# A change to a kernel

A Trainium2 kernel in raw Bass. Each change is traced through the code before it is run; then its result is given, and at the end why.

## The inputs

From the reference program:

~~~python
D_MODEL = 1024
BATCH = 1
SEQ = 512
DEPTH = 1
DEC_BATCH = 8
DEC_SEQ = 16
PAST_LEN = 512
CHUNK = 64
Q_BLOCK = 128
HEAD_DIM = 64
A_HEADS = 8
A_KV_HEADS = 2
A_REP = A_HEADS // A_KV_HEADS
IDX_HEADS = 4
IDX_DIM = 64
TOPK_MAX = 256
B_HEADS = 8
N_BRANCH = 2
ROPE_THETA = 10000.0
N_EXPERTS = 16
N_GROUPS = 4
EXP_PER_GROUP = N_EXPERTS // N_GROUPS
TOP_K = 2
D_EXPERT = 512
RMS_EPS = 1e-6
A_WIDTH = A_HEADS * HEAD_DIM
B_WIDTH = B_HEADS * HEAD_DIM
IN_SIZES = (A_WIDTH, A_KV_HEADS * HEAD_DIM, A_KV_HEADS * HEAD_DIM, IDX_HEADS * IDX_DIM, IDX_DIM,
            IDX_HEADS, B_WIDTH, B_WIDTH, B_WIDTH, N_BRANCH * D_MODEL)
N_IN = sum(IN_SIZES)
kernel_name = "hybrid_dsa_stickbreak_moe_stream_step"
_drawn_inputs = setup_inputs
def setup_inputs(seed: int = 0) -> dict:
    key = jax.random.key(seed)
    ks = jax.random.split(key, 24)
    def nrm(k, shape, scale):
        return jax.random.normal(k, shape, jnp.float32) * scale
    return {
        "x_prompt": nrm(ks[0], (BATCH, SEQ, D_MODEL), 1.0),
        "x_sample": nrm(ks[1], (DEC_BATCH, DEC_SEQ, D_MODEL), 1.0),
        "cache_a_k": nrm(ks[2], (DEPTH, DEC_BATCH, PAST_LEN, A_KV_HEADS, HEAD_DIM), 1.0),
        "cache_a_v": nrm(ks[3], (DEPTH, DEC_BATCH, PAST_LEN, A_KV_HEADS, HEAD_DIM), 1.0),
        "cache_idx_k": nrm(ks[4], (DEPTH, DEC_BATCH, PAST_LEN, IDX_DIM), 1.0),
        "cache_b_k": nrm(ks[5], (DEPTH, DEC_BATCH, PAST_LEN, B_HEADS, HEAD_DIM), 1.0),
        "cache_b_v": nrm(ks[6], (DEPTH, DEC_BATCH, PAST_LEN, B_HEADS, HEAD_DIM), 1.0),
        "c_prompt": nrm(ks[7], (BATCH, D_MODEL), 1.0),
        "c_sample": nrm(ks[8], (DEC_BATCH, D_MODEL), 1.0),
        "norm1_g": 1.0 + nrm(ks[9], (DEPTH, D_MODEL), 0.02),
        "norm2_g": 1.0 + nrm(ks[10], (DEPTH, D_MODEL), 0.02),
        "w_ada": nrm(ks[11], (DEPTH, D_MODEL, 6 * D_MODEL), 0.5 * D_MODEL ** -0.5),
        "b_ada": nrm(ks[12], (DEPTH, 6 * D_MODEL), 0.01),
        "w_in": nrm(ks[13], (DEPTH, D_MODEL, N_IN), D_MODEL ** -0.5),
        "qn_g": 1.0 + nrm(ks[14], (DEPTH, HEAD_DIM), 0.02),
        "kn_g": 1.0 + nrm(ks[15], (DEPTH, HEAD_DIM), 0.02),
        "w_branch_a": nrm(ks[16], (DEPTH, A_WIDTH, D_MODEL), A_WIDTH ** -0.5),
        "w_branch_b": nrm(ks[17], (DEPTH, B_WIDTH, D_MODEL), B_WIDTH ** -0.5),
        "w_out": nrm(ks[18], (DEPTH, D_MODEL, D_MODEL), D_MODEL ** -0.5),
        "w_router": nrm(ks[19], (D_MODEL, N_EXPERTS), D_MODEL ** -0.5),
        "b_router": nrm(ks[20], (N_EXPERTS,), 0.01),
        "w_exp_gate": nrm(ks[21], (DEPTH, N_EXPERTS, D_MODEL, D_EXPERT), D_MODEL ** -0.5),
        "w_exp_up": nrm(ks[22], (DEPTH, N_EXPERTS, D_MODEL, D_EXPERT), D_MODEL ** -0.5),
        "w_exp_down": nrm(ks[23], (DEPTH, N_EXPERTS, D_EXPERT, D_MODEL), D_EXPERT ** -0.5),
    }
def setup_inputs(seed=0):
    import zlib
    import numpy as np
    out = dict(_drawn_inputs(seed))
    spreads = {}
    factors = {'norm1_g': 2.948, 'qn_g': 8.0, 'kn_g': 3.014}
    for name, (base, spread) in spreads.items():
        noise = np.random.default_rng([zlib.crc32(name.encode()), seed]).standard_normal(out[name].shape)
        drawn = base * np.exp(spread * noise) if base else spread * noise
        out[name] = __import__('jax').numpy.asarray(drawn.astype(out[name].dtype))
    for name, factor in factors.items():
        out[name] = (out[name] * factor).astype(out[name].dtype)
    return out
~~~

## The kernel

This version passes the check below. Parts that the changes do not touch are left out, as marked.

~~~python
from contextlib import ExitStack
import numpy as np
import concourse.bass as bass
from concourse import mybir
F32 = mybir.dt.float32
BF16 = mybir.dt.bfloat16
I32 = mybir.dt.int32
U32 = mybir.dt.uint32
ALU = mybir.AluOpType
ACT = mybir.ActivationFunctionType
X = mybir.AxisListType.X
P = 128
D = 1024
KD = D // P
SEQ = 512
DEC_B, DEC_S, PAST = 8, 16, 512
NT = SEQ // P + DEC_B * DEC_S // P
TOK = NT * P
SMP = NT - 1
HD = 64
# ... lines 21 to 24 left out
NE, NG, EPG = 16, 4, 4
# ... lines 26 to 35 left out
OUT_OF_REACH = -3.0e38
# ... lines 37 to 44 stand in the diff
SLAB = 4096
# ... lines 46 to 51 left out
O_OA = O_VA + 640
# ... lines 53 to 59 stand in the diff
O_ST = O_MB + 960
O_TMP = O_ST + 180
N_TMP = 9830
MEM = O_TMP + N_TMP
def host_constants():
    i = np.arange(P)
    ident = np.eye(P, dtype=np.float32)
    neg_tri = -(i[:, None] >= i[None, :]).astype(np.float32)
    neg_ones = -np.ones((P, P), np.float32)
    own = (i[:, None] // DEC_S) == (i[None, :] // DEC_S)
    own_batch = np.where(own, 0.0, OUT_OF_REACH).astype(np.float32)
# ... lines 71 to 89 stand in the diff
    cb[:, 256:384] = np.where((i[None, :] // CHUNK) <= (i[:, None] // CHUNK), 0.0, -BIG)
# ... lines 91 to 107 left out
def build(nc, a, o, scratch):
    ctx = ExitStack()
    with ctx:
        def sem(name):
            return ctx.enter_context(nc.semaphore(name))
        mem = ctx.enter_context(nc.sbuf_tensor("mem", [P, MEM], F32))
        ps = ctx.enter_context(nc.psum_tensor("ps", [P, 8 * 512], F32))
        def view(at, n, pat=None, **dims):
            v = mem[:, at:at + n]
            return v if pat is None else v.rearrange(pat, **dims)
        def bview(at, n, pat=None, **dims):
# ... lines 119 to 144 left out
        ident = view(O_CF, 128)
# ... lines 146 to 151 left out
        eps = view(O_CF + 544 + UNITS, 1)
# ... lines 153 to 162 stand in the diff
        before_b = bview(O_CB + 192, 128)
        ones_b = bview(O_CB + 256, 128)
        pick_b = bview(O_CB + 320, 1024, "p (b n) -> p b n", b=DEC_B)
# ... lines 166 to 169 left out
        st = O_ST
# ... lines 171 to 234 left out
        rt = O_TMP + 4096
# ... lines 236 to 260 left out
        in_job_w = view(O_TMP + 7168 + 5 * P + 15 * UNITS, 10 * UNITS, "p (c j) -> p c j", j=UNITS)
# ... lines 262 to 294 stand in the diff
            return ps[:, 512 * i:512 * i + n]
        xp = a["x_prompt"].rearrange("b s d -> (b s) d")
# ... lines 297 to 304 stand in the diff
        def out_rows(name, t):
# ... lines 306 to 309 left out
        def slab_moves(s, n):
# ... lines 311 to 329 left out
            if s[0] in ("ak", "av"):
                v = f.rearrange("p (b c n) -> p b c n", b=DEC_B, c=4)
                src = a["cache_a_k" if s[0] == "ak" else "cache_a_v"][0].rearrange("b (c p) h d -> b p c (h d)", p=P)
# ... lines 333 to 459 left out
        def result(eng, key):
            eng.wait_ge(full[place[key][0]], nfull[key])
            return bank(place[key][0])
        def was_read(eng, key):
            eng.wait_ge(free[place[key][0]], place[key][1] + 1)
# ... lines 465 to 474 stand in the diff
        ro_st = (ro_st0, ro_st1)
        act_did, dve_did, pool_did = sem("act_did"), sem("dve_did"), sem("pool_did")
        (rows_zero, m9_first, modT_ready, hT_act, hT_dve) = (
            sem(n) for n in "rows_zero m9_first modT_ready hT_act hT_dve".split())
        (s9_ready, s9T_ready, m9_raw, m9_ready, h_sums, h_ready, sq_ready, ss10_ready,
         rms10_ready, ro_ready, qibd_ready, relu_used, kbt_ready, vb_ready, mask_ready) = (
            sem(n) for n in "s9_ready s9T_ready m9_raw m9_ready h_sums h_ready sq_ready ss10_ready "
                            "rms10_ready ro_ready qibd_ready relu_used "
                            " kbt_ready vb_ready mask_ready".split())
        (qabd_ready, nmax_ready, exp_ready, prob_ready, pT_act, pT_dve, av_done) = (
            sem(n) for n in " qabd_ready nmax_ready exp_ready prob_ready pT_act pT_dve av_done".split())
        (qbbd_ready, z_full, l_ready, sp_ready, cum_full, att_ready, kcT_act, kcT_dve, bv_done, ob_ready, ob_full,
         zq_full, zq_ready) = (
            sem(n) for n in "qbbd_ready z_full l_ready sp_ready cum_full att_ready kcT_act kcT_dve bv_done ob_ready "
                            "ob_full zq_full zq_ready".split())
        (sg_ready, gb_ready, merged, merge_read, x1_ready, sum2_ready, h2_ready, h2T_ready, e_in, e_out,
         sel_ready, jobs_ready, slots_ready, wo_done) = (
# ... lines 492 to 499 stand in the diff
        gx_ld = [sem(f"gate_half_loaded{g}") for g in range(2)]
# ... lines 501 to 513 stand in the diff
                self.eng, self.s, self.n = eng, s, 0
# ... lines 515 to 517 left out
            def settle(self):
                self.eng.wait_ge(self.s, self.n)
        def two_banks(sl):
            return ps[:, 512 * sl:512 * sl + 1024].rearrange("p (g n) -> p g n", g=2)
        def bcast(v, shape, axis):
            return v.unsqueeze(axis).broadcast_to(shape)
# ... lines 524 to 541 left out
        def _(sp):
# ... lines 543 to 545 left out
            for n, s in enumerate(slabs):
                if n >= NSLAB:
                    sp.wait_ge(slab_used, n - NSLAB + 1)
                for dst, src in slab_moves(s, n):
                    sp.dma_start(dst, src).then_inc(slab_ld[n % NSLAB], 16)
                if s == ("b", XB - 1):
                    sp.wait_ge(av_done, NA)
                    for w, n_ in enumerate(("cache_b_k", "cache_b_v")):
                        sp.dma_start(xb[w], a[n_][0, XB].rearrange("(c p) h d -> p c (h d)", p=P)).then_inc(xb_ld, 16)
                if n == NSLAB + 1:
                    sp.dma_start(view(O_CB, NCB // 2), a["const_b"]).then_inc(cb_ld, 16)
                if s == ("brb",):
                    sp.wait_ge(bv_done, NB)
                    sp.wait_ge(rows_st, 160)
                    for g in range(2):
# ... lines 561 to 567 stand in the diff
                expert_part(0, w)
            expert_part(1, 0)
            sp.wait_ge(wo_done, 1)
# ... lines 571 to 573 left out
            sp.wait_ge(e_in, 1)
            expert_part(2, 1)
# ... lines 576 to 589 stand in the diff
            g = nc.gpsimd
            for n_, at in (("b_ada", 0), ("norm1_g", 48), ("norm2_g", 56)):
                row = a[n_].rearrange("a (r n) -> (a r) n", n=P)
                pool.dma_start(rows_t[at:at + row.shape[0]], row).then_inc(rows_ld, 16)
            pool.wait_ge(rows_zero, 1)
            for i, n_ in enumerate(("qn_g", "kn_g")):
                pool.dma_start(rows_t[64 + i:65 + i, 0:HD], a[n_]).then_inc(rows_ld, 16)
            pool.wait_ge(slab_ld[1], 16)
            pool.dma_start(rot, a["rotary"]).then_inc(rot_ld, 16)
            def second_scale(i):
# ... lines 600 to 603 left out
                g.tensor_tensor(m, m, g9[:, i - 8, :], ALU.mult).then_inc(m9_ready, 1)
            g.memset(zeros, 0.0).then_inc(zeros_ready, 1)
            for t in range(NT):
# ... lines 607 to 613 stand in the diff
                pool.dma_start(out_rows("av", t), va[:, t, :]).then_inc(rows_st, 16)
# ... lines 615 to 619 left out
            for j in range(4):
                pool.dma_start(dst[j], m9[32 * j:32 * j + NCOND, 0:4, :]).then_inc(mod_st, 16)
# ... lines 622 to 636 left out
            for i in range(16):
# ... lines 638 to 642 left out
                g.tensor_tensor(mergedT[:, m, 320 * h:320 * h + 320], gb[i % 2][0], gb[i % 2][1],
                                ALU.add).then_inc(merged, 1)
# ... lines 645 to 651 stand in the diff
            for t in range(NT):
                pool.wait_ge(h2_ready, 2 * t + 2)
                pool.dma_start(h2d[P * t:P * t + P, :], h2[t % 2]).then_inc(h2_st[t % 2], 16)
            for t in range(NT):
                pool.dma_start(yd[P * t:P * t + P, :], x1[:, t, :]).then_inc(x1_st, 16)
            pool.wait_ge(slots_ready, 1)
            pool.wait_ge(h2_st[0], 48)
            pool.wait_ge(h2_st[1], 32)
# ... lines 660 to 707 stand in the diff
            pool.wait_ge(kb_st[0], 48)
            pool.wait_ge(kb_st[1], 32)
        @block.scalar
        def _(act):
# ... lines 712 to 779 left out
            for m in range(4):
                for h in range(2):
                    r = result(act, ("qb", m, h))
                    read(("qb", m, h), s.activation(qbT[:, m, 320 * h:320 * h + 320], r[:, 0:320], ACT.Copy,
                                                    scale=HD ** -0.5))
# ... lines 785 to 789 left out
            for j in range(4):
                r = result(act, ("idxT", j))
# ... lines 792 to 798 stand in the diff
# ... lines 799 to 926 left out
            for t in range(NT + 1):
# ... lines 928 to 944 left out
                if t < NT:
# ... lines 946 to 948 left out
                    s.activation(rstd2[:, t:t + 1], ssum2[:, t:t + 1], ACT.Sqrt, scale=1.0 / D, bias=eps).then_inc(sum2_ready, 1)
# ... lines 950 to 952 left out
            act.wait_ge(entries_ready, 1)
            s.activation(at_pos, at_pos_b, ACT.Copy).then_inc(at_pos_ready, 1)
            act.wait_ge(unit_w_ready, 1)
# ... lines 956 to 976 stand in the diff
            v = nc.vector
            def step(ins):
                own(ins)
                own.settle()
# ... lines 981 to 1005 left out
            for half in range(2):
# ... lines 1007 to 1020 left out
                wide = [P, 4, DEC_B, DEC_S]
# ... lines 1022 to 1029 left out
            for t in range(NT):
                x_ = tok[:, t, 0:960].rearrange("p (h d) -> p h d", d=HD)
# ... lines 1032 to 1053 left out
            for h in range(IH):
                for par in range(2):
                    src = featT[HD * (h % 2):HD * (h % 2) + HD, 5 + h // 2, SEQ:TOK].rearrange(
# ... lines 1057 to 1123 left out
            def sample_query(n):
# ... lines 1125 to 1128 left out
                if n < 8:
                    dst = qa_bd[hs, :, HD * h + DEC_S * k:HD * h + DEC_S * k + DEC_S]
                    src = featT[hs, k, SEQ:TOK]
                else:
                    dst, src = qb_bd[hs, :, k, DEC_S * h:DEC_S * h + DEC_S], qbT[hs, k, SEQ:TOK]
# ... lines 1134 to 1291 left out
            lg, aff, bi, ing, bm, oh1, oh2, pr, sb, t1, t2 = (R3[k] for k in "lg aff bi ing bm oh1 oh2 pr sb t1 t2".split())
# ... lines 1293 to 1297 left out
            dve.wait_ge(e_out, 100)
# ... lines 1299 to 1307 stand in the diff
            own(v.tensor_tensor(R4["s"], b4[:, :, :, 2], b4[:, :, :, 3], ALU.min))
# ... lines 1309 to 1337 left out
            dve.wait_ge(h2_st[0], 48)
# ... lines 1339 to 1356 stand in the diff
            for i, oh in enumerate((oh1, oh2)):
                step(v.tensor_tensor(t2, sb, oh, ALU.mult))
                step(v.tensor_reduce(slotf[:, :, i], t2, X, ALU.add))
            entries, wide = slotf.rearrange("p t i -> p (t i)"), [P, 2 * NT, UNITS]
# ... lines 1361 to 1364 left out
            for i in range(2):
                own(v.tensor_tensor(in_job[:, :, i, :], in_job[:, :, 2, :], bcast(entry_part[i], wide, 2), ALU.mult))
# ... lines 1367 to 1385 stand in the diff
                own(v.tensor_tensor(ew[:, :, i], aw[i], rden, ALU.mult))
            own.settle()
# ... lines 1388 to 1400 stand in the diff
            v.tensor_copy(unit_w[:, 0:UNITS], r[:, 0:UNITS]).then_inc(unit_w_ready, 1)
# ... lines 1402 to 1425 stand in the diff
            def slab_wait(s):
# ... lines 1427 to 1433 left out
            def turn4(dst, blocks):
                for k, b in enumerate(blocks):
                    last = tr(dst[:, P * k:P * k + P], b, ident)
                return last
# ... lines 1438 to 1444 left out
            def ada(i, used=1):
                n = slab_wait(("ada", i))
                b = may_fill(("ada", i))
                for k in range(KD + 1):
                    for j in range(4):
                        w, x_ = ((s9T[:, k, :], slab_k[n][:, k, P * j:P * j + P]) if k < KD else
# ... lines 1451 to 1885 left out
            pe.wait_ge(jobs_ready, 1)
            def hold(sm, val):
# ... lines 1888 to 1936 stand in the diff
def _out_shapes():
    p, s = (1, 1, SEQ), (1, DEC_B, DEC_S)
# ... lines 1939 to 1942 left out
def kernel(**inputs):
    import concourse.bacc as bacc
    from concourse.bass_utils import run_bass_kernel_spmd
# ... lines 1946 to 1951 stand in the diff
        a[name] = nc.dram_tensor(f"in_{name}", arr.shape, mybir.dt.from_np(arr.dtype), kind="ExternalInput").ap()
    shapes = _out_shapes()
# ... lines 1954 to 1960 stand in the diff
    return (y[0:SEQ].reshape(1, SEQ, D), y[SEQ:TOK].reshape(DEC_B, DEC_S, D)) + \
        tuple(r.results[0][f"out_{i}"] for i in range(2, len(shapes)))
~~~

## The check

Each version is built for the chip and then run in the instruction-level simulator with its race detector on. The run must end, and the outputs must be finite and agree with the reference within bounds. A version can fail by a data race, a semaphore race, a deadlock, NaN or inf, wrong values, a read of memory that it has not written, or a refusal by the build. The simulator fills memory that was never written with NaN and refuses most reads of bytes that still belong to an earlier tile.

## Change 1, to the kernel above

~~~diff
--- before.py
+++ after.py
@@ -37,8 +37,13 @@
 TAKEN = -3.39e38
 TAKEN_BELOW = -3.2e38
 COL = dict(qa=0, kvq=512, kiwi=1024, qb=1092, kb=1604, vb=2116, gl=2628)
-UNIT = 64
-UNITS = NE + 2 * TOK // UNIT
+UNIT = 32
+NQ = P // UNIT
+UNITS = 2 * NE + 36
+PAIRS = UNITS // 2
+MOST = TOK // UNIT
+QUART = D // NQ
+ORDER = [EPG * (e % NG) + e // NG for e in range(NE)]
 HALF = D // 2
 NCOND = 1 + DEC_B
 EXP_LN_SET = 6
@@ -53,7 +58,7 @@
 O_OB = O_OA + 2560
 O_H = O_OB + 2560
 O_CF = O_H + 5120
-NCF = 5 * 128 + 16 + 16 + 2 * UNITS + 4 * NT + 4 + 16
+NCF = 5 * 128 + 16 + 16 + UNITS + 4 * NT + MOST + 4 + 16
 O_CB = O_CF + NCF
 NCB = 5 * 128 + 2 * 8 * 128
 O_MB = O_CB + NCB // 2
@@ -71,19 +76,21 @@
     cf = np.zeros((P, NCF), np.float32)
     cf[:, 0:512] = np.concatenate([ident, neg_tri, neg_ones, own_batch], 1)
     cf[:, 512:528] = np.arange(16)
-    cf[:, 528:544] = np.arange(16) // EPG
+    cf[:, 528:544] = np.arange(16) % NG
     cf[:, 544:544 + UNITS] = np.arange(UNITS)
     cf[:, 544 + UNITS] = EPS
     c = 545 + UNITS
     token = np.repeat(np.arange(TOK).reshape(NT, P).T, 2, axis=1)
-    cf[:, c:c + 2 * NT] = 128 * (token // 64)
-    cf[:, c + 2 * NT:c + 4 * NT] = 2 * (token % 64)
+    cf[:, c:c + 2 * NT] = 64 * NQ * (token // 64)
+    cf[:, c + 2 * NT:c + 4 * NT] = NQ * (token % 64)
     c += 4 * NT
-    cf[:, c:c + UNITS] = UNIT * (1 + np.arange(UNITS))
-    cf[:, c + UNITS] = 2 * (TOK + i % UNIT)
-    cf[:, c + UNITS + 1:c + UNITS + 1 + P] = np.arange(P) % UNIT
-    cf[:, c + UNITS + 1 + P] = i // UNIT
-    cf[:, c + UNITS + 2 + P:c + UNITS + 18 + P] = (i[:, None] % 32) == np.arange(16)
+    cf[:, c:c + MOST] = UNIT * (1 + np.arange(MOST))
+    c += MOST
+    for j in range(2):
+        cf[:, c + j] = NQ * (TOK + UNIT * j + i % UNIT)
+    cf[:, c + 2:c + 2 + P] = np.arange(P) % UNIT
+    cf[:, c + 2 + P] = i // UNIT
+    cf[:, c + 3 + P:c + 19 + P] = (i[:, None] % 32) == np.arange(16)
     cb = np.zeros((P, NCB), np.float32)
     cb[:, 0:128] = ident
     cb[:, 128:256] = np.where(i[:, None] < i[None, :], 0.0, -BIG)
@@ -153,10 +160,13 @@
         at = O_CF + 545 + UNITS
         entry_part = [view(at + 2 * NT * i, 2 * NT) for i in range(2)]
         at += 4 * NT
-        job_end, spare_row = view(at, UNITS), view(at + UNITS, 1)
-        iota_p = view(at + UNITS + 1, P)
-        row_half = view(at + UNITS + 1 + P, 1)
-        sum_groups = view(at + UNITS + 2 + P, 16)
+        job_end = view(at, MOST)
+        at += MOST
+        spare_row = [view(at + j, 1) for j in range(2)]
+        iota_p = view(at + 2, P)
+        row_quart = view(at + 2 + P, 1)
+        sum_groups = view(at + 3 + P, 16)
+        assert at + 19 + P == O_CB
         ident_b = bview(O_CB, 128)
         later_b = bview(O_CB + 64, 128)
         chunk_b = bview(O_CB + 128, 128)
@@ -262,33 +272,34 @@
         assert 7168 + 5 * P + 25 * UNITS <= N_TMP
         dest, slot_token = view(O_TMP + 1280, UNITS), view(O_TMP + 1280 + UNITS, UNITS)
         cond_f, cond_i = view(O_TMP + 1280 + 2 * UNITS, UNITS), view(O_TMP + 1280 + 3 * UNITS, UNITS).bitcast(I32)
-        g2_rows = view(O_TMP + 2048, HALF)
-        yw = view(O_TMP + 2688, HALF)
-        cond_row = view(O_TMP + 2048 + HALF, UNITS + TOK // UNIT + 2).bitcast(U32)
-        idx_g2 = view(O_TMP + 2048 + HALF + UNITS + TOK // UNIT + 2, 1).bitcast(U32)
+        assert 4 * UNITS <= 320
+        g2_rows = [view(O_TMP + 2048 + QUART * j, QUART) for j in range(2)]
+        tb = O_TMP + 2560
+        ids = view(tb, 6 * (PAIRS + 2), "p (r k j) -> p r k j", k=3, j=2).bitcast(U32)
+        tb += 6 * (PAIRS + 2)
+        idx = view(tb, 6).bitcast(U32)
+        unit_n, unit_0, pairs = view(tb + 6, NE).bitcast(I32), view(tb + 22, NE).bitcast(I32), view(tb + 38, 1).bitcast(I32)
+        unit_w = view(tb + 39, UNITS + MOST)
+        odd_i, odd_f, pairs_f = view(tb + 39 + UNITS + MOST, 1).bitcast(I32), view(tb + 40 + UNITS + MOST, 1), view(tb + 41 + UNITS + MOST, 1)
+        assert tb + 42 + UNITS + MOST <= O_TMP + 4096
         cnt = view(rt + 80, 16); nt = view(rt + 96, 16)
         ends = [view(rt + 128 + 16 * i, 16) for i in range(2)]; base = view(rt + 160, 16)
         brb = view(st, 16)
         sel_b = bview(rt + 290, 80, "p (t e) -> p t e", t=NT)
-        found = view(rt + 330, 2 * NT * UNITS, "p (c j) -> p c j", j=UNITS)
-        over = view(rt + 330, NE * 9, "p (e k) -> p e k", k=9)
-        assert rt + 330 + 2 * NT * UNITS <= O_TMP + 7168
-        ids = view(st, 2 * (UNITS + TOK // UNIT + 2), "p (j a) -> p j a", a=2).bitcast(U32)
-        unit_n = view(st + 96, NE).bitcast(I32)
-        unit_0 = view(st + 112, NE).bitcast(I32)
-        idx_in, idx_out = (view(st + 128 + i, 1).bitcast(U32) for i in range(2))
-        unit_w = view(st + 130, UNITS + TOK // UNIT)
-        assert 130 + UNITS + TOK // UNIT <= 180
+        over = view(rt + 330, NE * (MOST - 2), "p (e k) -> p e k", k=MOST - 2)
+        assert rt + 330 + NE * (MOST - 2) <= O_TMP + 7168
         mw_at = [SLAB * (slab_no[("bra",)] % NSLAB), SLAB * (slab_no[("brb",)] % NSLAB), O_QB, O_QB + SLAB,
                  SLAB * (slab_no[("wo", 0)] % NSLAB), SLAB * (slab_no[("wo", 1)] % NSLAB), O_F, O_QB + 2 * SLAB, O_TMP + N_TMP - SLAB]
         assert O_QB + 3 * SLAB <= 33792 and rt + 330 <= O_TMP + N_TMP - SLAB
         mw = [view(i, SLAB) for i in mw_at]
-        hx = view(O_TMP, HALF)
-        hxT = view(O_TMP + 512, HALF, "p (c r) -> p c r", r=P)
-        sil = [view(O_TMP + 1024 + 128 * i, 128) for i in range(2)]
-        hid = [view(O_TMP + 1280 + 128 * i, 128) for i in range(2)]
-        hidT = [view(O_TMP + 1536 + 128 * i, 128) for i in range(2)]
-        yj = view(33792, HALF)
+        hx = [view(O_TMP + QUART * j, QUART) for j in range(2)]
+        hx_any = view(O_TMP, 2 * QUART)
+        hx_turn = view(O_TMP + 512, QUART)
+        hxT = view(O_TMP + 768, QUART, "p (c r) -> p c r", r=P)
+        sil, hid = view(O_TMP + 1024, P), view(O_TMP + 1152, P)
+        hidT = view(O_TMP + 1600, P)
+        yj = [view(33792 + QUART * j, QUART) for j in range(2)]
+        yj_any, g2_any = view(33792, 2 * QUART), view(O_TMP + 2048, 2 * QUART)
         ysum = [view(1024 * t, 1024) for t in range(NT)]
         zeros = view(O_TMP + 8470, 1024)
         def bank(i, n=512):
@@ -297,8 +308,8 @@
         xs = a["x_sample"].rearrange("b s d -> (b s) d")
         w_in, w_ada = a["w_in"][0], a["w_ada"][0]
         modd, h2d, yd = scratch
-        h2_halves, y_halves = (r.rearrange("r (h n) -> (r h) n", h=2) for r in (h2d, yd))
-        mod_halves = modd.rearrange("c (h n) -> (c h) n", n=HALF)
+        h2_quarts, y_quarts = (r.rearrange("r (h n) -> (r h) n", h=NQ) for r in (h2d, yd))
+        mod_quarts = modd.rearrange("c (h n) -> (c h) n", n=QUART)
         rows2 = {n: (o[i].rearrange("l b s h d -> (l b s) (h d)"), o[j].rearrange("l b s h d -> (l b s) (h d)"))
                  for n, i, j in (("ak", 2, 7), ("av", 3, 8), ("bk", 5, 10), ("bv", 6, 11))}
         rows2["ix"] = (o[4].rearrange("l b s d -> (l b s) d"), o[9].rearrange("l b s d -> (l b s) d"))
@@ -465,10 +476,10 @@
         def read(key, ins):
             ins.then_inc(free[place[key][0]], 1)
         (c_ld, cb_ld, c9_ld, rows_ld, m9_st0, m9_st1, rot_ld, rows_st, kb_st0, kb_st1, bc2_ld,
-         x1_ld,  h2_st0, h2_st1, g2_ld, entries_ready,
+         x1_ld,  h2_st0, h2_st1, entries_ready,
          ro_st0, ro_st1) = (
             sem(n) for n in "c_ld cb_ld c9_ld rows_ld m9_st0 m9_st1 rot_ld rows_st kb_st0 kb_st1 bc2_ld "
-                            "x1_ld h2_st0 h2_st1 g2_ld entries_ready "
+                            "x1_ld h2_st0 h2_st1 entries_ready "
                             "ro_st0 ro_st1".split())
         m9_st, kb_st, h2_st = ((m9_st0, m9_st1), (kb_st0, kb_st1),
                                       (h2_st0, h2_st1))
@@ -492,8 +503,7 @@
             sem(n) for n in "sg_ready gb_ready merged merge_read x1_ready sum2_ready h2_ready h2T_ready e_in "
                             "e_out sel_ready jobs_ready slots_ready wo_done".split())
         later_ready = sem("later_ready")
-        yw_ready, yw_free = sem("yw_ready"), sem("yw_free")
-        mod_st, x1_st, idx_g2_ready, cond_ready = sem("mod_st"), sem("x1_st"), sem("idx_g2_ready"), sem("cond_ready")
+        mod_st, x1_st, idx_ready, cond_ready = sem("mod_st"), sem("x1_st"), sem("idx_ready"), sem("cond_ready")
         lgs_ready = sem("lgs_ready")
         weights_ready, at_pos_ready, unit_w_ready = (sem(n) for n in "weights_ready at_pos_ready unit_w_ready".split())
         xb_ld = sem("xb_ld")
@@ -501,13 +511,13 @@
         w_ld = [sem(f"expert_part_loaded{i}") for i in range(9)]
         gate_used, up_used, down_used = sem("gate_used"), sem("up_used"), sem("down_used")
         wr_ld, tables_zero = sem("wr_ld"), sem("tables_zero")
-        idx_in_ready, idx_out_ready, hx_ld, x_full, hxT_ready = (
-            sem(n) for n in "idx_in_ready idx_out_ready hx_ld x_full hxT_ready".split())
+        hx_ld, g2_ld, y_st = ([sem(f"{n}{j}") for j in range(2)] for n in ("rows_loaded", "scale_loaded", "rows_added"))
+        x_in, hx_ready, x_full, hxT_ready = (sem(n) for n in "x_in hx_ready x_full hxT_ready".split())
         gate_full, up_full, sil_done, hid_done, hT_full, hidT_done = (
-            [sem(f"{n}{i}") for i in range(2)] for n in "gate_full up_full sil_done hid_done hT_full hidT_done".split())
-        down_full, yj_ready, y_st = (sem(n) for n in "down_full yj_ready y_st".split())
-        held = {e: sem(f"held_{e}") for e in ("act", "dve", "pe", "pool")}
-        zeros_ready, zeros_st, y_all = sem("zeros_ready"), sem("zeros_st"), sem("y_all")
+            sem(n) for n in "gate_full up_full sil_done hid_done hT_full hidT_done".split())
+        down_full, y_go, yj_ready = (sem(n) for n in "down_full y_go yj_ready".split())
+        held = {e: sem(f"held_{e}") for e in ("act", "dve", "pe", "pool", "sp")}
+        zeros_ready = sem("zeros_ready")
         tile_ld = [sem(f"tile_loaded{t}") for t in range(NT)]
         class Own:
             def __init__(self, eng, s):
@@ -561,7 +571,7 @@
                         sp.dma_start(gx[g], by_k(w_in, COL["gl"] + D * g + 512, 512)).then_inc(gx_ld[g], 16)
             def expert_part(e, w):
                 k = 3 * (e % 3) + w
-                src = a[("w_exp_gate", "w_exp_up", "w_exp_down")[w]][0, e].rearrange("(k p) n -> p k n", p=P)
+                src = a[("w_exp_gate", "w_exp_up", "w_exp_down")[w]][0, ORDER[e]].rearrange("(k p) n -> p k n", p=P)
                 sp.dma_start(mw[k].rearrange("p (k n) -> p k n", k=4 if w == 2 else KD), src).then_inc(w_ld[k], 16)
             sp.wait_ge(merge_read, 1)
             for w in range(3):
@@ -576,14 +586,21 @@
             sp.wait_ge(slots_ready, 1)
             sp.wait_ge(h2_st[0], 48)
             sp.wait_ge(h2_st[1], 32)
-            sp.wait_ge(hx_ld, 16)
+            sp.wait_ge(hx_ld[0], 16)
             sp.wait_ge(unit_w_ready, 1)
             expert_part(2, 2)
             for e in range(3, NE):
                 for w, part_used in enumerate((gate_used, up_used, down_used)):
                     sp.wait_ge(part_used, e - 2)
                     expert_part(e, w)
-            sp.wait_ge(y_all, 1)
+            def hold(sm, val):
+                sp.wait_ge(sm, val)
+                sp.sem_inc(held["sp"], 1)
+            n = nc.sync.value_load(pairs[0:1, 0:1], min_val=1, max_val=PAIRS)
+            for j in range(2):
+                hold(y_st[j], n * 16 + 16)
+                hold(hx_ld[j], n * 16 + 32)
+                hold(g2_ld[j], n * 16 + 16)
         @block.gpsimd
         def _(pool):
             own = Own(pool, pool_did)
@@ -607,7 +624,7 @@
                 pool.wait_ge(ro_ready, t + 1)
                 if t == 0:
                     pool.wait_ge(zeros_ready, 1)
-                    pool.dma_start(yd[TOK:TOK + UNIT, :], zeros[0:UNIT]).then_inc(zeros_st, 16)
+                    pool.dma_start(yd[TOK:TOK + 2 * UNIT, :], zeros[0:2 * UNIT]).then_inc(y_st[1], 16)
                 rs_ = ro[t % 2]
                 pool.dma_start(out_rows("ak", t), rs_[:, 512:640]).then_inc(ro_st[t % 2], 16)
                 pool.dma_start(out_rows("ix", t), rs_[:, 896:960]).then_inc(ro_st[t % 2], 16)
@@ -645,7 +662,7 @@
             pool.wait_ge(merge_read, 1)
             pool.dma_start(x1[:, 0:SMP, :], xp.rearrange("(t p) n -> p t n", p=P)).then_inc(x1_ld, 16)
             pool.dma_start(x1[:, SMP, :], xs).then_inc(x1_ld, 16)
-            pool.dma_start(brb, a["b_router"].unsqueeze(0).broadcast_to([P, NE])).then_inc(y_st, 16)
+            pool.dma_start(brb, a["b_router"].unsqueeze(0).broadcast_to([P, NE])).then_inc(y_st[0], 16)
             own(g.memset(wr, 0.0))
             own.settle()
             pool.dma_start(wr[:, :, 0:NE], a["w_router"].rearrange("(k p) n -> p k n", k=KD)).then_inc(wr_ld, 16)
@@ -660,48 +677,45 @@
             def hold(sm, v):
                 pool.wait_ge(sm, v)
                 pool.sem_inc(held["pool"], 1)
-            def gather(u, n):
-                g.tensor_copy(idx_in, ids[:, u, 0:1].rearrange("p j a -> p (j a)")).then_inc(idx_in_ready, 1)
-                hold(idx_in_ready, n)
-                pool.indirect_dma_start(hx, None, h2_halves,
-                                        bass.IndirectOffsetOnAxis(ap=idx_in, axis=0)).then_inc(hx_ld, 16)
-            def gather_scale(u, n):
-                g.tensor_copy(idx_g2, cond_row[:, u]).then_inc(idx_g2_ready, 1)
-                hold(idx_g2_ready, n)
-                pool.indirect_dma_start(g2_rows, None, mod_halves,
-                                        bass.IndirectOffsetOnAxis(ap=idx_g2, axis=0)).then_inc(g2_ld, 16)
-            gather(slice(0, 1), 1)
-            pool.wait_ge(x_full, 1)
-            gather(slice(1, 2), 2)
-            pool.sem_inc(yw_free, 1)
+            def gather(j, at):
+                pool.indirect_dma_start(hx[j], None, h2_quarts, bass.IndirectOffsetOnAxis(ap=at, axis=0)).then_inc(hx_ld[j], 16)
+            def gather_scale(j, at):
+                pool.indirect_dma_start(g2_rows[j], None, mod_quarts,
+                                        bass.IndirectOffsetOnAxis(ap=at, axis=0)).then_inc(g2_ld[j], 16)
+            gather(0, ids[:, 0, 0, 0:1])
+            gather(1, ids[:, 0, 0, 1:2])
+            for j in range(2):
+                pool.wait_ge(hx_ld[j], 16)
+                pool.sem_inc(x_in, 1)
+                pool.wait_ge(hx_ready, j + 1)
+                gather(j, ids[:, 1, 0, j:j + 1])
             pool.wait_ge(cond_ready, 1)
             pool.wait_ge(mod_st, 64)
             pool.wait_ge(m9_st[0], 64)
-            gather_scale(slice(0, 1), 1)
+            for j in range(2):
+                gather_scale(j, ids[:, 1, 1, j:j + 1])
             pool.wait_ge(x1_st, 16 * NT)
-            pool.wait_ge(zeros_st, 16)
-            for e in range(NE):
-                n = g.value_load(unit_n[0:1, e:e + 1], min_val=1, max_val=TOK // UNIT)
-                at = g.value_load(unit_0[0:1, e:e + 1], min_val=0, max_val=UNITS - 1)
-                with pool.Fori(0, n) as i:
-                    u = at + i
-                    hold(x_full, u + 2)
-                    gather(bass.ds(u + 2, 1), u + 3)
-                    hold(y_st, u * 16 + 16)
-                    g.tensor_copy(idx_out, ids[:, bass.ds(u, 1), 1:2].rearrange("p j a -> p (j a)")).then_inc(idx_out_ready, 1)
-                    hold(yw_ready, u + 1)
-                    hold(g2_ld, u * 16 + 16)
-                    g.tensor_tensor(yj, yw, g2_rows, ALU.mult).then_inc(yj_ready, 1)
-                    hold(idx_out_ready, u + 1)
-                    hold(yj_ready, u + 1)
-                    pool.sem_inc(yw_free, 1)
-                    pool.indirect_dma_start(y_halves, bass.IndirectOffsetOnAxis(ap=idx_out, axis=0), yj, None,
-                                            compute_op=ALU.add).then_inc(y_st, 16)
-                    gather_scale(bass.ds(u + 1, 1), u + 2)
-            hold(y_st, (at + n) * 16 + 16)
-            hold(hx_ld, (at + n) * 16 + 32)
-            hold(g2_ld, (at + n) * 16 + 16)
-            pool.sem_inc(y_all, 1)
+            pool.wait_ge(y_st[0], 16)
+            pool.wait_ge(y_st[1], 16)
+            pool.wait_ge(hx_ld[0], 32)
+            pool.sem_inc(x_in, 1)
+            pool.wait_ge(jobs_ready, 1)
+            n = g.value_load(pairs[0:1, 0:1], min_val=1, max_val=PAIRS)
+            with pool.Fori(0, n) as i:
+                g.tensor_copy(idx, ids[:, bass.ds(i + 2, 1)].rearrange("p r k j -> p (r k j)")).then_inc(idx_ready, 1)
+                hold(idx_ready, i + 1)
+                for j in range(2):
+                    hold(hx_ready, i * 2 + j + 3)
+                    gather(j, idx[:, j:j + 1])
+                    hold(hx_ld[1 - j], i * 16 + 32 + 16 * j)
+                    pool.sem_inc(x_in, 1)
+                    hold(g2_ld[j], i * 16 + 16)
+                    hold(y_st[j], i * 16 + 16)
+                    pool.sem_inc(y_go, 1)
+                    hold(yj_ready, i * 2 + j + 3)
+                    pool.indirect_dma_start(y_quarts, bass.IndirectOffsetOnAxis(ap=idx[:, 4 + j:5 + j], axis=0), yj[j], None,
+                                            compute_op=ALU.add).then_inc(y_st[j], 16)
+                    gather_scale(j, idx[:, 2 + j:3 + j])
             pool.wait_ge(rows_st, 160)
             pool.wait_ge(ro_st[0], 96)
             pool.wait_ge(ro_st[1], 64)
@@ -792,7 +806,7 @@
                 read(("idxT", j), s.activation(idxT[:, j, :], r, ACT.Copy))
             act.wait_ge(ro_st[0], 96)
             act.wait_ge(ro_st[1], 64)
-            act.wait_ge(zeros_st, 16)
+            act.wait_ge(y_st[1], 16)
             for h in range(IH):
                 r = result(act, ("sdot", h))
                 read(("sdot", h), s.activation(relu[0][:, h, 0:PAST], r, ACT.Relu))
@@ -956,21 +970,25 @@
             def hold(sm, val):
                 act.wait_ge(sm, val)
                 act.sem_inc(held["act"], 1)
+            def copy_rows(at):
+                s.activation(hx_turn, hx_any[:, at], ACT.Copy).then_inc(hx_ready, 1)
+            act.wait_ge(x_in, 1)
+            copy_rows(slice(0, QUART))
+            act.wait_ge(x_in, 2)
+            act.wait_ge(x_full, 1)
+            copy_rows(slice(QUART, 2 * QUART))
+            act.wait_ge(jobs_ready, 1)
             for e in range(NE):
-                if e == 0:
-                    act.wait_ge(jobs_ready, 1)
-                n = s.value_load(unit_n[0:1, e:e + 1], min_val=1, max_val=TOK // UNIT)
+                n = s.value_load(unit_n[0:1, e:e + 1], min_val=2, max_val=MOST + 1)
                 at = s.value_load(unit_0[0:1, e:e + 1], min_val=0, max_val=UNITS - 1)
                 with act.Fori(0, n) as i:
                     u = at + i
-                    for c in range(2):
-                        hold(gate_full[c], u + 1)
-                        s.activation(sil[c], bank(1 + 2 * c, 128), ACT.Silu).then_inc(sil_done[c], 1)
-                    hold(down_full, u + 1)
-                    hold(yw_free, u + 1)
-                    s.activation(yw, bank(7), ACT.Copy, scale=unit_w[:, bass.ds(u, 1)]).then_inc(yw_ready, 1)
+                    hold(gate_full, u + 1)
+                    s.activation(sil, bank(1, P), ACT.Silu).then_inc(sil_done, 1)
+                    hold(x_in, u + 3)
+                    hold(x_full, u + 2)
+                    copy_rows(bass.ds((u & 1) * QUART, QUART))
                 act.sem_inc(gate_used, 1)
-                act.sem_inc(down_used, 1)
         @block.vector
         def _(dve):
             own = Own(dve, dve_did)
@@ -1299,9 +1317,9 @@
             step(v.tensor_reduce(rsm, aff, X, ALU.add))
             step(v.reciprocal(rrc, rsm))
             step(v.tensor_tensor(aff, aff, bcast(rrc, full3, 2), ALU.mult))
-            dve.wait_ge(y_st, 16)
+            dve.wait_ge(y_st[0], 16)
             step(v.tensor_tensor(bi, aff, bcast(brb, full3, 1), ALU.add))
-            b4 = bi.rearrange("p t (g e) -> p t g e", e=EPG)
+            b4 = bi.rearrange("p t (e g) -> p t g e", g=NG)
             own(v.tensor_tensor(R4["p"], b4[:, :, :, 0], b4[:, :, :, 1], ALU.max))
             own(v.tensor_tensor(R4["q"], b4[:, :, :, 0], b4[:, :, :, 1], ALU.min))
             own(v.tensor_tensor(R4["r"], b4[:, :, :, 2], b4[:, :, :, 3], ALU.max))
@@ -1339,18 +1357,15 @@
             dve.wait_ge(h2_st[1], 32)
             r = result(dve, "cnt")
             step(v.tensor_copy(cnt, r[:, 0:NE]))
-            wide = [P, NE, 9]
-            step(v.tensor_tensor(over, bcast(job_end[:, 0:9], wide, 1), bcast(cnt, wide, 2), ALU.is_lt))
+            wide = [P, NE, MOST - 2]
+            step(v.tensor_tensor(over, bcast(job_end[:, 1:MOST - 1], wide, 1), bcast(cnt, wide, 2), ALU.is_lt))
             step(v.tensor_reduce(nt, over, X, ALU.add))
-            step(v.tensor_scalar(nt, nt, 1.0, None, ALU.add))
+            step(v.tensor_scalar(nt, nt, 2.0, None, ALU.add))
             njobs = nt
             step(v.tensor_tensor_scan(ends[0], njobs, njobs, 0.0, ALU.add, ALU.max))
             end = ends[0]
             step(v.tensor_tensor(base, end, njobs, ALU.subtract))
-            own(v.tensor_copy(unit_n, njobs))
             own(v.tensor_copy(unit_0, base))
-            own.settle()
-            dve.sem_inc(jobs_ready, 1)
             step(v.tensor_scalar(base, base, float(UNIT), None, ALU.mult))
             r = result(dve, "pre")
             step(v.tensor_tensor(sb, r[:, 0:NT * NE].rearrange("p (t e) -> p t e", t=NT), bcast(base, full3, 1), ALU.add))
@@ -1367,19 +1382,32 @@
             own(v.tensor_tensor(at_pos_b, bcast(iota_p, [P, 2 * NT, P], 1), bcast(entry_pos, [P, 2 * NT, P], 2), ALU.is_equal))
             own.settle()
             dve.sem_inc(entries_ready, 1)
+            own(v.memset(ids, 0))
+            step(v.tensor_copy(odd_i, end[:, NE - 1:NE]))
+            step(v.tensor_scalar(odd_i, odd_i, 1, None, ALU.bitwise_and))
+            step(v.tensor_copy(odd_f, odd_i))
+            own(v.tensor_tensor(pairs_f, end[:, NE - 1:NE], odd_f, ALU.add))
+            step(v.tensor_tensor(nt[:, NE - 1:NE], nt[:, NE - 1:NE], odd_f, ALU.add))
+            own(v.tensor_scalar(pairs, pairs_f, 0.5, None, ALU.mult))
+            own(v.tensor_copy(unit_n, nt))
+            own.settle()
+            dve.sem_inc(jobs_ready, 1)
             for i, oh in enumerate((oh1, oh2)):
                 step(v.tensor_tensor(t2, aff, oh, ALU.mult))
                 step(v.tensor_reduce(aw[i], t2, X, ALU.add))
             step(v.tensor_tensor(den, aw[0], aw[1], ALU.add))
             r = result(dve, "slots")[:, 0:3 * UNITS].rearrange("p (a j) -> p a j", a=3)
-            own(v.memset(ids[:, UNITS:UNITS + 2, :], 0))
+            by_pair = [t_.rearrange("p (r j) -> p r j", j=2) for t_ in (slot_token, dest, cond_f)]
             step(v.tensor_copy(slot_token, r[:, 0, :]))
             step(v.tensor_tensor(slot_token, slot_token, r[:, 1, :], ALU.add))
-            own(v.tensor_scalar(ids[:, 0:UNITS, 0], slot_token, row_half, None, ALU.add))
+            own(v.tensor_scalar(ids[:, 0:PAIRS, 0, :], by_pair[0], row_quart, None, ALU.add))
             own(v.tensor_scalar(dest, r[:, 2, :], -1.0, None, ALU.add))
             own.settle()
-            step(v.scalar_tensor_tensor(dest, dest, spare_row, slot_token, ALU.mult, ALU.subtract))
-            step(v.tensor_scalar(ids[:, 0:UNITS, 1], dest, -1.0, row_half, ALU.mult, ALU.add))
+            for j in range(2):
+                own(v.scalar_tensor_tensor(by_pair[1][:, :, j], by_pair[1][:, :, j], spare_row[j], by_pair[0][:, :, j], ALU.mult,
+                                           ALU.subtract))
+            own.settle()
+            step(v.tensor_scalar(ids[:, 2:PAIRS + 2, 2, :], by_pair[1], -1.0, row_quart, ALU.mult, ALU.add))
             dve.sem_inc(slots_ready, 1)
             step(v.reciprocal(rden, den))
             for i in range(2):
@@ -1388,13 +1416,12 @@
             own(v.tensor_tensor(in_job_w, in_job[:, :, 2, :], bcast(ew.rearrange("p t i -> p (t i)"), wide, 2), ALU.mult))
             own.settle()
             dve.sem_inc(weights_ready, 1)
-            step(v.tensor_scalar(cond_f, slot_token, 2.0 * (SEQ - DEC_S), 0.0, ALU.subtract, ALU.max))
+            step(v.tensor_scalar(cond_f, slot_token, float(NQ * (SEQ - DEC_S)), 0.0, ALU.subtract, ALU.max))
             step(v.tensor_copy(cond_i, cond_f))
-            step(v.tensor_scalar(cond_i, cond_i, (2 * DEC_S).bit_length() - 1, None, ALU.logical_shift_right))
+            step(v.tensor_scalar(cond_i, cond_i, (NQ * DEC_S).bit_length() - 1, None, ALU.logical_shift_right))
             step(v.tensor_copy(cond_f, cond_i))
-            step(v.tensor_scalar(cond_f, cond_f, 12.0, 10.0, ALU.mult, ALU.add))
-            own(v.memset(cond_row[:, UNITS:UNITS + 2], 0))
-            own(v.tensor_scalar(cond_row[:, 0:UNITS], cond_f, row_half, None, ALU.add))
+            step(v.tensor_scalar(cond_f, cond_f, 6.0 * NQ, 5.0 * NQ, ALU.mult, ALU.add))
+            own(v.tensor_scalar(ids[:, 1:PAIRS + 1, 1, :], by_pair[2], row_quart, None, ALU.add))
             own.settle()
             dve.sem_inc(cond_ready, 1)
             r = result(dve, "slot_w")
@@ -1402,24 +1429,41 @@
             def hold(sm, val):
                 dve.wait_ge(sm, val)
                 dve.sem_inc(held["dve"], 1)
-            def turn_x():
-                v.tensor_copy(hxT, bank(0).rearrange("p (c r) -> p c r", c=4)).then_inc(hxT_ready, 1)
+            def rows_turned():
+                v.tensor_copy(hxT, bank(0, QUART).rearrange("p (c r) -> p c r", c=2)).then_inc(hxT_ready, 1)
+            def hidden_turned(u):
+                hold(hT_full, u)
+                v.tensor_copy(hidT, bank(5, P)).then_inc(hidT_done, 1)
+            def scaled_rows(u):
+                hold(down_full, u)
+                hold(y_go, u)
+                at = bass.ds(((u + 1) & 1) * QUART, QUART)
+                v.scalar_tensor_tensor(yj_any[:, at], bank(7, QUART), unit_w[:, bass.ds(u - 1, 1)], g2_any[:, at], ALU.mult,
+                                       ALU.mult).then_inc(yj_ready, 1)
+            def unit(u, before=True):
+                if before:
+                    hidden_turned(u)
+                hold(sil_done, u + 1)
+                hold(up_full, u + 1)
+                v.tensor_tensor(hid, sil, bank(2, P), ALU.mult).then_inc(hid_done, 1)
+                hold(x_full, u + 2)
+                rows_turned()
+                if before:
+                    scaled_rows(u)
+            dve.sem_inc(yj_ready, 2)
             dve.wait_ge(x_full, 1)
-            turn_x()
+            rows_turned()
             for e in range(NE):
-                n = v.value_load(unit_n[0:1, e:e + 1], min_val=1, max_val=TOK // UNIT)
-                at = v.value_load(unit_0[0:1, e:e + 1], min_val=0, max_val=UNITS - 1)
-                with dve.Fori(0, n) as i:
-                    u = at + i
-                    for c in range(2):
-                        hold(sil_done[c], u + 1)
-                        hold(up_full[c], u + 1)
-                        v.tensor_tensor(hid[c], sil[c], bank(2 + 2 * c, 128), ALU.mult).then_inc(hid_done[c], 1)
-                        hold(hT_full[c], u + 1)
-                        v.tensor_copy(hidT[c], bank(5)[:, P * c:P * c + P]).then_inc(hidT_done[c], 1)
-                    hold(x_full, u + 2)
-                    turn_x()
+                n = v.value_load(unit_n[0:1, e:e + 1], min_val=2, max_val=MOST + 1)
+                at = v.value_load(unit_0[0:1, e:e + 1], min_val=2 if e else 0, max_val=UNITS - 1)
+                unit(at, before=e > 0)
+                if e:
+                    dve.sem_inc(down_used, 1)
+                with dve.Fori(1, n) as i:
+                    unit(at + i)
                 dve.sem_inc(up_used, 1)
+            hidden_turned(at + n)
+            scaled_rows(at + n)
         @block.tensor
         def _(pe):
             mm, tr = nc.tensor.matmul, nc.tensor.transpose
@@ -1888,49 +1932,57 @@
                 pe.wait_ge(sm, val)
                 pe.sem_inc(held["pe"], 1)
             def turn_x():
-                turn4(bank(0), [hx[:, P * c:P * c + P] for c in range(4)]).then_inc(x_full, 1)
-            def project(w, b, c, done):
+                for c in range(2):
+                    last = tr(bank(0)[:, P * c:P * c + P], hx_turn[:, P * c:P * c + P], ident)
+                last.then_inc(x_full, 1)
+            def project(w, b, done):
                 for k in range(KD):
-                    x_ = hxT[:, k % 4, UNIT * (k // 4):UNIT * (k // 4) + UNIT]
-                    for h in range(2):
-                        last = mm(b[UNIT * h:UNIT * h + UNIT, 0:P], x_, w[:, k, 256 * h + P * c:256 * h + P * c + P],
+                    x_ = hxT[:, k % 2, UNIT * (k // 2):UNIT * (k // 2) + UNIT]
+                    for h in range(NQ):
+                        last = mm(b[UNIT * h:UNIT * h + UNIT, 0:P], x_, w[:, k, P * h:P * h + P],
                                   start=(k == 0), stop=(k == KD - 1), skip_group_check=True)
                 last.then_inc(done, 1)
-            def turn_h(c):
-                tr(bank(5)[:, P * c:P * c + P], hid[c], ident).then_inc(hT_full[c], 1)
-            def down(w, c):
-                for h in range(2):
-                    for n in range(2):
-                        last = mm(bank(7)[UNIT * n:UNIT * n + UNIT, :], hidT[c][:, UNIT * h:UNIT * h + UNIT],
-                                  w[:, 2 * h + c, 512 * n:512 * n + 512], start=(c == 0 and h == 0), stop=(c == 1 and h == 1),
+            def turn_h():
+                tr(bank(5, P), hid, ident).then_inc(hT_full, 1)
+            def down(w):
+                for h in range(NQ):
+                    for n_ in range(NQ):
+                        last = mm(bank(7)[UNIT * n_:UNIT * n_ + UNIT, 0:QUART], hidT[:, UNIT * h:UNIT * h + UNIT],
+                                  w[:, h, QUART * n_:QUART * n_ + QUART], start=(h == 0), stop=(h == NQ - 1),
                                   skip_group_check=True)
-                return last
-            pe.wait_ge(hx_ld, 16)
+                last.then_inc(down_full, 1)
+            def parts(e):
+                return [mw[3 * (e % 3) + w].rearrange("p (k n) -> p k n", k=4 if w == 2 else KD) for w in range(3)]
+            def last_down(u, e):
+                pe.wait_ge(w_ld[3 * (e % 3) + 2], 16 * (e // 3 + 1))
+                hold(hidT_done, u)
+                hold(yj_ready, u + 1)
+                down(parts(e)[2])
+            def unit(u, e, e_before):
+                hold(hxT_ready, u + 1)
+                if e_before is not None:
+                    hold(hid_done, u)
+                project(parts(e)[0], bank(1), gate_full)
+                if e_before is not None:
+                    turn_h()
+                project(parts(e)[1], bank(2), up_full)
+                hold(hx_ready, u + 2)
+                turn_x()
+                if e_before is not None:
+                    last_down(u, e_before)
+            pe.wait_ge(hx_ready, 1)
             turn_x()
             for e in range(NE):
-                n = nc.tensor.value_load(unit_n[0:1, e:e + 1], min_val=1, max_val=TOK // UNIT)
-                at = nc.tensor.value_load(unit_0[0:1, e:e + 1], min_val=0, max_val=UNITS - 1)
-                part = [mw[3 * (e % 3) + w].rearrange("p (k n) -> p k n", k=4 if w == 2 else KD) for w in range(3)]
+                n = nc.tensor.value_load(unit_n[0:1, e:e + 1], min_val=2, max_val=MOST + 1)
+                at = nc.tensor.value_load(unit_0[0:1, e:e + 1], min_val=2 if e else 0, max_val=UNITS - 1)
                 for w in range(2):
                     pe.wait_ge(w_ld[3 * (e % 3) + w], 16 * (e // 3 + 1))
-                with pe.Fori(0, n) as i:
-                    u = at + i
-                    hold(hxT_ready, u + 1)
-                    project(part[0], bank(1), 0, gate_full[0])
-                    project(part[1], bank(2), 0, up_full[0])
-                    project(part[0], bank(3), 1, gate_full[1])
-                    hold(hid_done[0], u + 1)
-                    turn_h(0)
-                    project(part[1], bank(4), 1, up_full[1])
-                    hold(hidT_done[0], u + 1)
-                    pe.wait_ge(w_ld[3 * (e % 3) + 2], 16 * (e // 3 + 1))
-                    down(part[2], 0)
-                    hold(hid_done[1], u + 1)
-                    turn_h(1)
-                    hold(hx_ld, u * 16 + 32)
-                    turn_x()
-                    hold(hidT_done[1], u + 1)
-                    down(part[2], 1).then_inc(down_full, 1)
+                unit(at, e, e - 1 if e else None)
+                with pe.Fori(1, n) as i:
+                    unit(at + i, e, e)
+            hold(hid_done, at + n)
+            turn_h()
+            last_down(at + n, NE - 1)
 _INS = ["x_prompt", "x_sample", "cache_a_k", "cache_a_v", "cache_idx_k", "cache_b_k", "cache_b_v", "c_prompt", "c_sample",
         "norm1_g", "norm2_g", "w_ada", "b_ada", "w_in", "qn_g", "kn_g", "w_branch_a", "w_branch_b", "w_out", "w_router",
         "b_router", "w_exp_gate", "w_exp_up", "w_exp_down"]
@@ -1946,6 +1998,8 @@
     nc = bacc.Bacc("TRN2", target_bir_lowering=False, num_devices=1)
     arrays, a = {}, {}
     given = {n: np.ascontiguousarray(inputs[n]) for n in _INS}
+    given["w_router"] = np.ascontiguousarray(inputs["w_router"][:, ORDER])
+    given["b_router"] = np.ascontiguousarray(inputs["b_router"][ORDER])
     given.update(host_constants())
     for name, arr in given.items():
         arrays[f"in_{name}"] = arr
@@ -1954,7 +2008,7 @@
     outs = [None, None] + [nc.dram_tensor(f"out_{i}", s, F32, kind="ExternalOutput").ap()
                            for i, s in enumerate(shapes) if i >= 2]
     scratch = (nc.dram_tensor("mod_rows", (NCOND, 6 * D), F32).ap(), nc.dram_tensor("h2_rows", (TOK, D), F32).ap(),
-               nc.dram_tensor("out_y", (TOK + UNIT, D), F32, kind="ExternalOutput").ap())
+               nc.dram_tensor("out_y", (TOK + 2 * UNIT, D), F32, kind="ExternalOutput").ap())
     build(nc, a, outs, scratch)
     r = run_bass_kernel_spmd(nc, [arrays], core_ids=[0])
     y = r.results[0]["out_y"]
~~~

### Trace

1. Hunks in order.
- Constants: UNIT 64→32, NQ=4, UNITS=2·16+36=68, PAIRS=34, MOST=20, QUART=256, `ORDER`.
- Constant tensor: `job_end` shrinks to MOST, two spare rows, quarter ids, group iota `% NG`.
- Views: `ids` by pair, `idx`, `unit_n`, `unit_w`, `hx`, `hx_turn`, `yj` move.
- Semaphores: `hx_ld`, `g2_ld`, `y_st` per parity; new `x_in`, `hx_ready`, `y_go`; `yw_*`, `y_all` and `zeros_st` go.
- SP: permuted weights, final waits. Pool: loop over pairs. ACT: Silu and `copy_rows`. DVE: tables, software-pipelined units. PE: banks 0, 1, 2, 5, 7, with 32-row outputs in 1, 2 and 7.
- Host: router columns permuted, `out_y` has 64 spare rows.

2. Does the constant area agree? NCF = 640+16+16+68+20+20+4+16 = 800. The view's `at` reaches 545+68+20+20 = 653, and 653+19+128 = 800, which the new assert demands. The host's `c` goes 613, 633, 653 and its last write ends at 800. They agree.

3. Scratch. `dest` to `cond_i` take 1280..1552, and `hidT` starts at 1600. `ids` is 2560..2776, `idx` to 2782, `unit_n`/`unit_0` to 2814, `pairs` 2814, `unit_w` 2815..2903, odd cells to 2906. 7168+640+1700 = 9508 is under 9830. `over` ends at rt+330+288, below the 7168 that its assert demands. The place of `at_pos` is left out, so its overlap with these cells cannot be excluded from the print. Whether left-out lines still use `found` also cannot be seen.

4. Can UNITS overflow? nt = 2 + the number of limits 64..608 below cnt, so cnt 640 gives 20. Excess needs 65 entries for the first unit and 32 for each more; 1280 entries, at most 640 per expert, give at most 36. Total ≤ 68. An odd total adds one empty unit to the last expert, so `MOST + 1` is the right bound. `nt[:, NE-1:NE]` is changed after the scan made `end`, so bases do not shift.

5. Ids. `entry_part` holds 256·(token//64) ≤ 2304 and 4·(token%64) ≤ 252, both exact in bf16 if the left-out matmul uses it. A full slot gives dest 0, then 4·token + quarter; an empty one gives -1, then 4·(640+32j+i%32) + quarter ≤ 2815, inside (640+64)·4 = 2816 rows. Scale: (4t−1984)/64 shifted by 6, times 24 plus 20 plus quarter; columns 5·1024 in quarters are 20..23. Correct.

6. Router order. Position e holds expert 4·(e%4)+e//4, whose group is e%4, matching `% NG` and `"p t (e g) -> p t g e"`. `expert_part` loads `ORDER[e]`. Order inside a group is kept.

7. Pool loop against ids. Index r has gather pair r, scale pair r−1, destination pair r−2. Pass i reads `ids[:, i + 2]`: gather pair i+2, scale i+1, scatter i. i=0 handles units 4,5 / 2,3 / 0,1. Last i=33 reads index 35 of 36; the tail is zeroed by `v.memset(ids, 0)`, so it gathers row 0 harmlessly.

8. Prologue. `hx_ld[0]`≥16 gives `x_in`=1; copy 1 gives `hx_ready`=1, PE turns, `x_full`=1; copy 2 follows and unit 3's rows are gathered. `x_in`=3 follows `hx_ld[0]`≥32. For i=0, j=0: hold `hx_ready`≥3, which is ACT unit 0's copy after `x_in`≥3 and `x_full`≥2; PE reaches `x_full`=2 on `hx_ready`≥2. Then `hx_ld[1]`≥32 (unit 3) gives `x_in`=4, then `y_go`=1. j=1: `hx_ready`≥4, `hx_ld[0]`≥48, `x_in`=5.

9. Does Pool wait for DVE while DVE waits for Pool? At j=0 Pool holds `yj_ready`≥3. DVE adds 2 first, then in unit 1 needs sil 2, `x_full` 3 and `down_full` 1. Sil 2 needs ACT's unit 0 copy and `gate_full` 2; `x_full` 3 needs `hx_ready` 3; PE `last_down(1)` needs `yj_ready`≥2. All are met without Pool's next trip. In a middle unit u the same differences hold. At the end DVE's `scaled_rows(at + n)` and PE's closing `last_down` supply the last `yj_ready`. SP's totals match: y_st 16+16n, hx_ld 32+16n, g2_ld 16+16n.

10. PE buffers. Bank 1 is rewritten after `hold(hid_done, u)`, which implies Silu read it and the product read bank 2. Bank 0 waits on `hxT_ready`, bank 5 on the earlier `hidT_done`, bank 7 on `yj_ready`. Is start=True in four places of bank 7 unsafe? The Trainium skill's PSUM page confines the clear to bank × 32-partition quadrant, and each `n_` has its own quadrant; starts at 0/32/64/96 are legal. `hidT` is rewritten after `hT_full`, issued behind the previous down; matmuls complete in order.

11. Weights. `gate_used` follows the last Silu, `up_used` the last product, `down_used` the previous expert's last scaled rows. SP needs down_used up to 13; DVE gives 15.

12. Two scatters overlap now: unit u+1 waits only for its own parity. Can they name one row? Adjacent units are of one expert (distinct tokens) or of neighbouring positions, whose groups differ by `e % NG`; each expert has at least two units, so no third expert falls between. If the left-out selection keeps both choices in one group, as `ing` suggests, rows are disjoint; spare rows differ by j. The DMA page's lost-accumulate warning concerns the same bytes, so it is not met.

13. Is `idx` safe? `g.tensor_copy(idx, ...)` of pass i+1 is issued with scatter and scale gather j=1, and others, of pass i not waited for. The old code waited for each DMA before rewriting its index. The offsets are consumed by Pool's own descriptor generation, earlier on the same queue, and the data transfer itself does not need them. But the GPSIMD page says consecutive Pool instructions are no barrier between cores; no line closes this, and whether the detector counts the offset read until DMA completion is not settled by the print. It remains a possible race.

14. `own(v.tensor_copy(unit_0, base))` is followed by an in-place rewrite of `base` with no settle. It is a read then a later write on the in-order Vector queue; the skill's stale case is read-after-write. A smaller doubt.

15. Operands: `scalar_tensor_tensor` has one PSUM input and SBUF partners starting at partition 0. GpSimd touches SBUF only. The register slice `((u + 1) & 1) * QUART` stays within 512 columns, and `unit_w` index at most 87 of 88.

16. Weighing: arithmetic, counts and buffer turns agree throughout. The riskiest new access is the rewrite of `idx`; the closest thing that orders it is the Pool queue, on which the earlier indirect DMAs generated their descriptors. A data race there is the main alternative. The forecast is a pass, with moderate confidence.

Verdict before the run: it passes the check (chance of passing: 60 in 100).

### Result

The version failed with a data race.

~~~text
RaceCondition: Single-core race (core 0)
WRITE(mem) without proper synchronization with prior op READ(mem) that updates rows_added0 to 32, but this WRITE only waited on rows_added0 >= 16.
Prior Instruction I-529 :  PL DMACopy out=[dt.float32@out_y_set:[[256, 2816], [1, 256]]] in=[dt.float32@mem_set+33792:[[53178, 128], [1, 256]], dt.uint32@mem_set+46128:[[53178, 128], [1, 1]], R[Pool_last_index_527]] queue=qPoolDynamic mode=Copy oob_is_err=True cce_op=AluOpType.add single_packet=False ant_dge_precooked=False  update:S[rows_added0]+=16
Current Instruction I-487 :  PL TensorCopy out=[dt.uint32@mem_set+46124:[[53178, 128], [1, 6]]] in=[dt.uint32@mem_set:R[Pool_tmp_496][[53178, 128], [1, 6]]]  update:S[idx_ready]++1
~~~

## Trying a fix

Step 13 found it. The scatter for `j` = 0 reads `idx` column 4 (46128) until `rows_added0` reaches 32; the next pass's six-column copy from 46124 has only seen 16. Each column must be refilled after its own DMA's wait; gather and scale columns share the slip.

~~~diff
--- before.py
+++ after.py
@@ -702,8 +702,9 @@
             pool.wait_ge(jobs_ready, 1)
             n = g.value_load(pairs[0:1, 0:1], min_val=1, max_val=PAIRS)
+            idx_at = idx.rearrange("p (r k j) -> p r k j", k=3, j=2)
             with pool.Fori(0, n) as i:
-                g.tensor_copy(idx, ids[:, bass.ds(i + 2, 1)].rearrange("p r k j -> p (r k j)")).then_inc(idx_ready, 1)
-                hold(idx_ready, i + 1)
                 for j in range(2):
+                    g.tensor_copy(idx_at[:, :, 0:1, j:j + 1], ids[:, bass.ds(i + 2, 1), 0:1, j:j + 1]).then_inc(idx_ready, 1)
+                    hold(idx_ready, i * 4 + 2 * j + 1)
                     hold(hx_ready, i * 2 + j + 3)
                     gather(j, idx[:, j:j + 1])
@@ -713,4 +714,6 @@
                     hold(y_st[j], i * 16 + 16)
                     pool.sem_inc(y_go, 1)
+                    g.tensor_copy(idx_at[:, :, 1:3, j:j + 1], ids[:, bass.ds(i + 2, 1), 1:3, j:j + 1]).then_inc(idx_ready, 1)
+                    hold(idx_ready, i * 4 + 2 * j + 2)
                     hold(yj_ready, i * 2 + j + 3)
                     pool.indirect_dma_start(y_quarts, bass.IndirectOffsetOnAxis(ap=idx[:, 4 + j:5 + j], axis=0), yj[j], None,
~~~

Scale and scatter columns are refilled behind `g2_ld[j]` and `y_st[j]` at 16i+16, the previous pass's totals. Gather column 0 follows last pass's `hx_ld[0]` wait, column 1 this pass's `hx_ld[1]` wait. Four copies per pass match the `idx_ready` counts. Scatters of the two parities may still overlap. The risks are the four-dimensional slices with a register offset, and a second race hidden until now; neither outweighs the closed ordering. Chance of passing: 77 in 100.

The patched version passed the check.

The run confirms that the refills no longer race; the patched version was not run on a chip. It cures the fault: every column is refilled behind the wait for its last DMA. Both scatters may still overlap, and the cost is four small copies and waits per pass in place of one. "gather and scale columns share the slip" is too wide: gather column 0 was already awaited, by `hold(hx_ld[1 - j], i * 16 + 32 + 16 * j)` at `j` = 1. Holding the remaining semaphores ahead of the single copy would also mend it, with less overlap.

## Why change 1 failed

The message supplies the rule that the race detector applies: an indirect DMA's offsets count as being read until its completion increment. Before the change, `hold(y_st, u * 16 + 16)` and `hold(g2_ld, u * 16 + 16)` stood ahead of the copies into `idx_out` and `idx_g2`.

Chip: unclear, not run. The GPSIMD page has two Q7 cores generate descriptors and makes consecutive Pool instructions no barrier, so other cores could rewrite offsets early; the last `gather_scale` of a pass stands directly ahead of the next copy.

The trace in hindsight. Step 13 found the exact place, and recorded that the old code waited for each DMA. It still assumed that "the data transfer itself does not need them", and step 16 then let the Pool queue order the rewrite. The GPSIMD page cited in step 13 denies that queue order is a barrier between cores.

The removed lines showed the need. Besides the two holds on `y_st` and `g2_ld`, PE's `hold(hx_ld, u * 16 + 32)`, passed on through `x_full`, protected `idx_in`. The new copy stood ahead of the matching holds of its own trip.

Step 14's smaller doubt, the `unit_0` copy followed by the rewrite of `base`, is not touched by the patch, and the patched version passed with it in place.

To carry over. When a buffer that holds the offsets of indirect DMAs is refilled in a loop, as after a merge of separate index cells, check for every DMA that reads a refilled cell that a wait for its completion precedes the refill. A wait later in the same trip does not protect the offsets.
